# A change to a kernel

A Trainium2 kernel in raw Bass. Each change is traced through the code before it is run; then its result is given, and at the end why.

## The inputs

From the reference program:

~~~python
D_MODEL = 1024
BATCH = 1
SEQ = 256
DEPTH = 2
MIX_WIDTH = D_MODEL
SSD_HEADS = 8
SSD_HEAD_DIM = 64
SSD_INNER = SSD_HEADS * SSD_HEAD_DIM
SSD_GROUPS = 2
SSD_STATE = 128
SSD_CONV = 4
SSD_CHUNK = 256
SSD_XBC = SSD_INNER + 2 * SSD_GROUPS * SSD_STATE
SC_HEADS = 4
SC_HEAD_DIM = 64
SC_WIDTH = SC_HEADS * SC_HEAD_DIM
SC_CONV = 3
NSA_HEADS = 4
NSA_HEAD_DIM = 64
NSA_WIDTH = NSA_HEADS * NSA_HEAD_DIM
NSA_KV = NSA_HEAD_DIM
CMP_BLOCK = 32
CMP_STRIDE = 16
CMP_HIDDEN = 128
SEL_BLOCK = 64
SEL_TOPK = 16
SEL_LOCAL = 2
WINDOW = 512
Q_BLOCK = 128
ROPE_THETA = 10000.0
D_FF = 2752
FFN_CONV = 3
EPS = 1e-6
NEG = -1e30
FORCE = 1e9
IN_SIZES = (SSD_INNER, SSD_XBC, SSD_HEADS, SC_WIDTH, SC_WIDTH, SC_WIDTH, NSA_WIDTH,
            NSA_KV, NSA_KV, NSA_KV, NSA_KV, NSA_KV, NSA_KV, 3 * NSA_HEADS)
N_IN = sum(IN_SIZES)
GRID_W = 64
CTX_LEN = 256
N_MIXERS = 4
N_MOD = 9
D_FF_2 = 2816
ROPE_BASE = 10000.0
ROPE_DIM = 64
NEG_INF = -1e30
MLA_HEADS = 8
MLA_Q_RANK = 512
MLA_NOPE = 128
def setup_inputs(seed=0):
    out = dict(first_inputs(seed))
    for name, value in second_inputs(seed + 1).items():
        if name != "x":
            out[name + "_2"] = value
    return out
def setup_inputs(seed=0):
    import zlib
    import numpy as np
    out = dict(_drawn_inputs(seed))
    spreads = {}
    factors = {'ssd_d': 5.875,
     'ssd_norm_w': 3.509,
     'cmp_k_pos': 8.0,
     'cmp_v_pos': 8.0,
     'ffn_norm_w': 3.17,
     'ffn_conv_b': 3.16,
     'final_norm_w': 2.776,
     'mod_b_2': 2.872,
     'norm_g_2': 8.0,
     'final_norm_g_2': 2.802,
     'mla_q_norm_2': 8.0,
     'mla_kv_norm_2': 8.0,
     'swa_sink_2': 8.0}
    for name, (base, spread) in spreads.items():
        noise = np.random.default_rng([zlib.crc32(name.encode()), seed]).standard_normal(out[name].shape)
        drawn = base * np.exp(spread * noise) if base else spread * noise
        out[name] = jnp.asarray(drawn.astype(out[name].dtype))
    for name, factor in factors.items():
        out[name] = (out[name] * factor).astype(out[name].dtype)
    return out
~~~

## The kernel

This version passes the check below. Parts that the changes do not touch are left out, as marked.

~~~python
from contextlib import ExitStack
import concourse.bass as bass
import numpy as np
from concourse import mybir
F32 = mybir.dt.float32
F32R = mybir.dt.float32r
ALU = mybir.AluOpType
ACT = mybir.ActivationFunctionType
AXX = mybir.AxisListType.X
P = 128
DM = 1024
KD = DM // P
T = 256
# ... lines 14 to 22 left out
CMP_BLOCK, CMP_STRIDE, N_CMP = 32, 16, 15
# ... lines 24 to 29 left out
MLA_HEADS, SWA_HEADS, SWA_KV = 8, 16, 4
# ... lines 31 to 49 left out
WIDTH = {name: width for name, _, width in STAGES}
# ... lines 51 to 66 left out
for _name, _count, _ in STAGES:
# ... lines 68 to 107 left out
for _k, (_name, _n, _) in enumerate(ORDER):
# ... lines 109 to 127 left out
CONSTS, CONST_W = table([("ident", P), ("tri", 2 * T), ("rot", P), ("cos1", T), ("sin1", T), ("cos2", T), ("sin2", T),
# ... lines 129 to 137 left out
class Chain:
    def __init__(self, eng, sem):
        self.eng, self.sem, self.n = eng, sem, 0
    def __call__(self, ins):
        self.n += 1
        ins.then_inc(self.sem, 1)
        self.eng.wait_ge(self.sem, self.n)
# ... lines 145 to 173 left out
def two_blocks(nc, xT, ctxT, params_d, consts_d, weights, out_d):
    ctx = ExitStack()
    with ctx:
# ... lines 177 to 185 left out
        def S(name):
            if name not in sems:
                sems[name] = ctx.enter_context(nc.semaphore(name))
            return sems[name]
# ... lines 190 to 227 left out
        A = bytes_at[0]
# ... lines 229 to 248 left out
        swr = sb("swr", [P, 2, 2 * T], at=A)
# ... lines 250 to 260 left out
        bank = [ctx.enter_context(nc.psum_tensor(f"bank{b}", [P, 512], F32)) for b in range(8)]
# ... lines 262 to 264 left out
        def con(name, a=0, b=None):
            at, w = CONSTS[name]
            return consts[:, at + a:at + (w if b is None else b)]
# ... lines 268 to 271 left out
        ident = con("ident")
# ... lines 273 to 282 left out
        lat_lo = [sb(f"lat_lo{i}", [P, 3, 512], F32R, at=H + 16384 * i + 10240) for i in range(2)]
        key_rope, at = region(6 * 512, 512)
        pairs = []
        for _ in range(2):
            qn, at = region(at, 2, 512)
            qr, at = region(at, 512)
            qrot, at = region(at, T)
            kn, at = region(at, 2, 512)
            vv, at = region(at, 4, T)
            pairs.append((qn, qr, qrot, kn, vv))
        lat, _ = region(7 * 512 + 3840, 6, 512)
        swP = sb("swP", [P, 2, 2, 512], at=M)
        swPT = sb("swPT", [P, 2, 2, 512], at=M + 8192)
        sq_q, at = region(KD * 2 * T, 8, T)
        sq_qrot, at = region(at, 8, T)
        sq_k, at = region(at, SWA_KV, 512)
        sq_v, at = region(at, 4, T)
        def latent_low(k):
# ... lines 301 to 308 stand in the diff
        def h_of(N):
            return h_wide if N > T else h_thin
        def raw_of(k, shifted=False):
            if k == KD - 1:
                return raw_end if shifted else raw_last
            return [x[:, k, :] for x in raw_in]
        def hidden(half, N):
            return half[:, :].rearrange("p (n t) -> p n t", t=N)
        def mod(l, c, k, s):
            q = (l * N_MOD + c) * KD + k
            return modT[:, q, s:s + 1]
        def ctx_scaled(k):
            return sil[:, k % 2, k // 2 % 2 * T:k // 2 % 2 * T + T]
        def part_bank(m, s):
            return bank[6] if (m, s) == (KD - 2, 1) else bank[4] if s else bank[4 + m % 2]
        mla_out_bank = bank[2][:, :]
        swa_out_bank = bank[0][:, 0:T]
        def out_bank(m):
            return bank[(0, 2, 3, 4, 5, 6, 0, 2)[m]]
        def token_sum(b):
            return bank[7][:, 4 * b:4 * b + 4]
        rstd_spread = bank[7][:, T:2 * T]
        def head_sum(b):
            return bank[1][:, 4 * b:4 * b + 4]
        head_rstd = bank[1][:, T:2 * T]
        def in_bank(j):
            return bank[(j + 1) % 2 if j < 9 else 0]
        halves = (slice(0, 64), slice(64, P))
        def compressed(u):
            return bank[1][:, 0:2 * N_CMP] if u else bank[2][:, T:T + 2 * N_CMP]
        def nsa_unit(u):
            i, b = u // 2, u % 2
# ... lines 341 to 346 stand in the diff
        @block.sync
        def _(sp):
            for q in (0, 2, 3):
                sp.dma_start(res[:, 2 * q:2 * q + 2, 0:T], xT[:, 2 * q:2 * q + 2, :]).then_inc(S(f"x_in{q}"), 16)
            sp.sem_inc(S("raw_free"), RAW)
            for k, (name, n, width) in enumerate(ORDER):
                if (name, n) == ("l0_in", IN_ORDER[3]):
                    sp.dma_start(params[:, KD:PARAM_W], params_d[:, KD:PARAM_W]).then_inc(S("params_in"), 16)
                if (name, n) == ("l0_in", IN_ORDER[4]):
                    sp.dma_start(consts[:, P:CONST_W], consts_d[:, P:CONST_W]).then_inc(S("consts_in"), 16)
                if (name, n) == ("l0_out", 0):
                    sp.dma_start(res[:, :, T:2 * T], ctxT).then_inc(S("ctx_in"), 16)
                sp.wait_ge(S("raw_free"), k + 1)
                slot = raw_slot(name, n)
                src = weights[name][n]
                if name == "mod":
                    src = weights[name][n * P:(n + 1) * P].rearrange("q p k -> q (p k)")
# ... lines 364 to 372 left out
        def _(pool):
# ... lines 374 to 402 left out
        def _(pe):
            tally = Tally()
            take = tally.take
            def mm(out, lhsT, rhs, start, stop):
                return nc.tensor.matmul(out, lhsT, rhs, start=start, stop=stop, skip_group_check=True)
# ... lines 408 to 435 left out
            def cols(w, a, n=P):
                return both(w, slice(None), slice(a, a + n))
# ... lines 438 to 450 left out
            def keep_clock(n):
                for _ in range(n):
# ... lines 453 to 488 left out
            def norm_by_stream():
# ... lines 490 to 492 left out
                def one(s):
                    at = slice(s * T, (s + 1) * T)
# ... lines 495 to 501 left out
            def first_norm():
# ... lines 503 to 505 left out
                def one(_):
# ... lines 507 to 523 left out
            def first_panels(name, order, ready, sums, sums_at=4):
                ws = {}
                for s in order:
                    at = slice(s * T, (s + 1) * T)
                    for n in range(2):
                        for k in range(KD):
# ... lines 530 to 533 left out
                            for half in range(2):
                                last = mm3(bank[2 * n + half][:, at], cols(ws[n], (half * KD + k) * P),
                                           both(h_wide, slice(None), k, at), k == 0, k == KD - 1)
# ... lines 537 to 540 left out
            def project_by_stream(name, ready):
# ... lines 542 to 544 left out
                for n in range(KD // 2):
                    w = panel(name, n)
                    for s, at in ((0, slice(0, T)), (1, slice(T, 2 * T))) if n == KD // 2 - 1 else ((0, slice(0, 2 * T)),):
                        for t in range(2):
# ... lines 549 to 554 left out
                            for k in range(0 if m else MLA_OUT_BEGUN, KD):
                                if m == 0:
                                    ready(k)
                                last = mm3(o[:, at], cols(w, (t * KD + k) * P), both(h, slice(None), k, at),
# ... lines 559 to 566 left out
            def down_by_stream(name, mid_base):
# ... lines 568 to 570 left out
                def tile(m, w, k, at, s=0):
                    return mm3(part_bank(m, s)[:, at], cols(w, k * P), both(f, slice(None), k, at), k == 0, k == HALF_FF - 1)
                ws = []
                for m in range(KD):
# ... lines 575 to 577 left out
                    for k in range(HALF_FF):
                        if m == 0 and k in (0, HALF_FF - 1):
                            pe.wait_ge(S("ff_mid"), mid_base + HALF_FF - (0 if k else 1))
                        last = tile(m, ws[m], k, slice(0, 2 * T if m < KD - 2 else T))
                    last.then_inc(S("panels_used" if m < KD - 2 else "part_done"), 1)
                for m in (KD - 2, KD - 1):
                    if m == KD - 1:
                        pe.wait_ge(S("res_done"), b + KD - 1)
                    for k in range(HALF_FF):
                        last = tile(m, ws[m], k, slice(T, 2 * T), 1)
# ... lines 588 to 591 left out
            def project(name, N, ready):
                b = take("res_done", KD)
                h = h_of(N)
                for n in range(KD // 2):
                    w = panel(name, n)
                    for t in range(2):
# ... lines 598 to 600 left out
                        for k in range(0 if m else SWA_OUT_BEGUN, KD):
                            if m == 0:
                                ready(k)
                            last = mm3(bank[4 + t][:, 0:N] if m else swa_out_bank, cols(w, (t * KD + k) * P),
                                       both(h, slice(None), k), k == 0, k == KD - 1)
                        last.then_inc(S("panels_used" if t else "half_panel"), 1)
            def down(name, N, mid_base):
# ... lines 608 to 611 left out
                for n in [panel_at(name, step) for step in range(KD * per)]:
# ... lines 613 to 616 left out
                    for k in range(HALF_FF):
# ... lines 618 to 622 left out
                        else:
                            last = mm3(bank[4 + m % 2][:, 0:N], cols(w, k * P), both(f, slice(None), at), *edges)
                    last.then_inc(S("panels_used"), 1)
            def up(name, count, N, sem, ready=None, first=0):
                b = take(sem, count)
                h = h_of(N)
                for n in range(first, count):
                    w = panel(name, n)
                    if n >= 2:
                        pe.wait_ge(S(sem), b + n - 1)
                    for half in range(2):
                        o = bank[2 * (n % 2) + half][:, 0:N]
                        for k in range(KD):
                            if ready and n == half == 0:
                                ready(k)
                            last = mm3(o, cols(w, (half * KD + k) * P), both(h, slice(None), k), k == 0, k == KD - 1)
# ... lines 639 to 694 left out
            def mixers(l):
# ... lines 696 to 703 left out
                for k in range(KD):
# ... lines 705 to 709 left out
                    for tb in range(2):
                        o, x = bank[2 + tb][:, 0:T], both(h, slice(None), k, slice(tb * P, (tb + 1) * P))
# ... lines 712 to 754 left out
                def in_steps(a, b):
                    for i in range(a, b):
# ... lines 757 to 761 left out
                        last = mm3(in_bank(j)[:, t * T:(t + 1) * T], cols(held[0], (t * KD + k) * P),
                                   both(h, slice(None), k), k == 0, k == KD - 1)
# ... lines 764 to 776 left out
                for i, t in enumerate((U_KCVC, U_KS, U_Q, U_Q + 1)):
                    last = mm(bank[2 + i // 2][:, (i % 2) * T:(i % 2 + 1) * T], con("rot"), U[:, t, PAD:UW], True, True)
# ... lines 779 to 785 left out
                tri = con("tri").rearrange("p (b t) -> p b t", b=2)
# ... lines 787 to 801 left out
                for i in range(CMP_BLOCK // 2):
                    for c in range(2):
                        rows, at = 64 * c + 32 * (i % 2), (16 * c + i) * N_CMP
                        last = mm(bank[6][rows:rows + 32, 0:P], tpos[:, at:at + 32], ws[c][:, i * P:(i + 1) * P], i < 2, i >= 14)
# ... lines 806 to 808 left out
                def scores(u):
                    i, _, qs, W = nsa_unit(u)
# ... lines 811 to 816 left out
                    for r in range(2):
                        for h2, rows in enumerate(halves):
                            mm(bank[2 + h2][:, r * W:(r + 1) * W], krq[rows, 2 + i, qs], krq[rows, r ^ h2, 0:W], True, True)
# ... lines 820 to 856 left out
                def head_pair(t):
# ... lines 858 to 861 left out
                    for kb, to, at in ((0, slice(0, T), slice(0, T)), (1, slice(P, T), slice(T, 384))):
                        for h2, rows in enumerate(halves):
                            hh = 2 * t + h2
                            last = mm(o[rows, to], xdt[:, kb, hh * 64:(hh + 1) * 64], p[:, h2, at], kb == 0, kb == 1)
                    last.then_inc(S("ssd_y"), 1)
                def flips(u):
                    _, b, _, _ = nsa_unit(u)
# ... lines 869 to 883 left out
                def product(u):
                    _, b, _, _ = nsa_unit(u)
                    pe.wait_ge(S("nsa_turned"), n0 + u + 1)
                    o = bank[6 + u % 2]
                    for h2, rows in enumerate(halves):
                        mm(o[rows, 0:P], vc[:, :], nPCT[0:N_CMP, h2, :], True, False)
                    for c in range(2 * b + 2):
                        branch, kb = divmod(c, b + 1)
                        for h2, rows in enumerate(halves):
                            last = mm(o[rows, 0:P], tm[:, kb, 8 + 64 * branch:72 + 64 * branch],
# ... lines 894 to 898 left out
                def out_part(n, ks):
                    for t in range(2):
                        for k in ks:
# ... lines 902 to 906 left out
                            last = mm3(out_bank(2 * n + t)[:, 0:T], cols(ws[n], (t * KD + k) * P), both(h, slice(None), k),
# ... lines 908 to 978 left out
            for i, n in ((2, 1), (3, 3)):
                w = panel("mla_down", n)
                pe.wait_ge(S("lat_evac"), i - 1)
                for t in range(2 if n < 3 else 1):
                    for k in range(KD):
                        last = mm3(bank[2 * (i % 2) + t][:, :], cols(w, (t * KD + k) * P), both(h, slice(None), k),
                                   k == 0, k == KD - 1)
                last.then_inc(S("panels_used"), 1)
            b, a, c = take("norm_sq", 4), take("sq_added", 2), take("rms_done", 1)
            pe.wait_ge(S("rms_done"), c)
            pe.wait_ge(S("norm_sq"), b + 4)
            pe.wait_ge(S("sq_added"), a + 2)
            for b4 in range(4):
                blk = slice(b4 * P, (b4 + 1) * P)
                mm(bank[7][:, 4 * b4:4 * b4 + 4], sq_sum[:, blk], inv[512][:, 0:4], True, False)
                last = mm(bank[7][:, 4 * b4:4 * b4 + 4], sq[:, 1, blk], inv[512][:, 0:4], False, True)
            last.then_inc(S("norm_sum"), 1)
            pe.wait_ge(S("lat_evac"), 4)
            mm(bank[4][:, 0:T], con("rot"), key_rope[:, 0:T], True, True).then_inc(S("rotated"), 1)
# ... lines 998 to 1005 stand in the diff
                for k in range(K):
                    wh, wl = cols(w, at0 + k * P)
                    mm(o, wh, lat_hi[:, src + k, :], k == 0, False)
                    mm(o, wl, lat_hi[:, src + k, :], False, False)
                for k in range(K):
                    if p == 0 and t in (0, 4):
                        pe.wait_ge(S("q_low" if t else "kv_low"), k + 1)
                    last = mm(o, cols(w, at0 + k * P)[0], latent_low(src + k), False, k == K - 1)
                return last
            def pair_keys(p):
                w = panel(f"mla_pair{p}", 1)
                if p == 0:
# ... lines 1018 to 1025 stand in the diff
                        b4 = 2 * (t - 2) + tb
                        o, blk = pair_bank(p, t)[:, tb * T:(tb + 1) * T], slice(b4 * P, (b4 + 1) * P)
                        for k in range(2):
                            wh, wl = cols(w, 512 + k * T, T)
                            mm(o, lat_hi[:, 4 + k, blk], wh, k == 0, False)
                            mm(o, lat_hi[:, 4 + k, blk], wl, False, False)
                            last = mm(o, latent_low(4 + k)[:, blk], wh, False, k == 1)
                    last.then_inc(S("pair_tile" if t == 2 else "panels_used"), 1)
            def pair_queries(p, scores=None):
                w = panel(f"mla_pair{p}", 0)
                if p == 0:
                    pe.wait_ge(S("q_high"), 4)
                for t in range(4, 7):
# ... lines 1039 to 1048 stand in the diff
                if u:
                    pe.wait_ge(S("lat_max"), u)
                if b == 0:
                    pe.wait_ge(S("pair_rope"), p + 1)
                for h2 in range(2):
                    mm(bank[h2][:, 0:W], qn[:, h2, q], kn[:, h2, 2 * T - W:2 * T], True, False)
                if b < 2:
                    for h2, rows in enumerate(halves):
                        mm(bank[h2][:, 0:T], qrot[rows, q], key_rope[rows, 0:T], False, False)
                for h2, rows in enumerate(halves):
                    last = mm(bank[h2][:, W - T:W], qr[rows, q], key_rope[rows, T:2 * T], False, True)
                last.then_inc(S("lat_scored"), 1)
            def lat_flips(u):
                W = lat_unit(u)[3]
                for h2 in range(2):
                    pe.wait_ge(S("lat_probs"), 2 * u + h2 + 1)
                    if u:
                        pe.wait_ge(S("lat_turned"), 2 * u + h2 - 1)
# ... lines 1067 to 1070 left out
            def lat_products(u):
                p, b, _, W = lat_unit(u)
                vv, nk = pairs[p % 2][4], W // P
# ... lines 1074 to 1080 left out
                last.then_inc(S("lat_prod"), 1)
            def mla_out_ready(k):
                pe.wait_ge(S("lat_low"), 4 * (k // 2) + 4)
            def mla_out_begin(a, b):
                w = panel("mla_o", 0)
                for k in range(a, b):
                    mla_out_ready(k)
                    mm3(mla_out_bank, cols(w, k * P), both(h, slice(None), k), k == 0, False)
            pair_keys(0)
            pair_queries(0)
            pair_keys(1)
            pe.wait_ge(S("key_rope"), 1)
            lat_scores(0)
            pair_queries(1, lambda: lat_scores(1))
            for u in range(16):
                lat_flips(u)
                if u >= 14:
# ... lines 1098 to 1105 stand in the diff
                    pair_queries(u // 4 + 1)
            sums = project_by_stream("mla_o", mla_out_ready)
# ... lines 1108 to 1119 stand in the diff
                if u == 0:
                    pe.wait_ge(S("swa_evac"), 6)
                    pe.wait_ge(S("swa_rope"), 4)
                elif u >= 2:
                    pe.wait_ge(S("swa_max"), u - 1)
                if u == 12:
                    pe.wait_ge(S("swa_rope"), 5)
                for a, x in ((0, sq_qrot), (T, sq_q)):
                    for h2, rows in enumerate(heads):
                        last = mm(bank[2 * (u % 2) + h2][:, a:a + T], x[rows, i, q],
                                  sq_k[rows, i // 4 * 2 + (i // 2 % 2 ^ h2), a:a + T], True, True)
                last.then_inc(S("swa_scored"), 1)
            for n in range(7):
                w = panel_part("swa_qkv", n, 0)
                if 2 <= n <= 4:
                    pe.wait_ge(S("swa_evac"), n - 1)
                if n == 0:
                    for k in range(KD):
# ... lines 1138 to 1140 left out
                        for t in range(2):
                            last = mm3(bank[0][:, t * T:(t + 1) * T], cols(w, (t * KD + k) * P),
                                       both(h, slice(None), k, slice(0, T)), k == t == 0, k == KD - 1)
                        if k == 4:
                            sums(1)
                for t in range(2) if n else ():
                    if n < 4:
                        for k in range(KD):
                            if n == 1 and t == 0 and k == KD // 2:
                                panel("swa_qkv", n)
                            last = mm3(bank[n % 2][:, t * T:(t + 1) * T], cols(w, (t * KD + k) * P),
                                       both(h, slice(None), k, slice(0, T)), k == 0, k == KD - 1)
                    elif n < 6:
                        if t:
                            continue
                        for k in range(KD):
                            if n == 4:
                                ready(1, k)
                            last = mm3(bank[2 * (n % 2)][:, :], cols(w, k * P), both(h, slice(None), k),
                                       k == 0, k == KD - 1)
                    else:
                        for tb in range(2):
                            c = 2 * t + tb
                            if c == 2:
                                swa_scores(0)
                                swa_scores(1)
                            elif c == 3:
                                swa_scores(2)
# ... lines 1169 to 1182 stand in the diff
                        pe.wait_ge(S("swa_turned"), 2 * u + h2 - 1)
                    pe.wait_ge(S("swa_probs"), 2 * u + h2 + 1)
                    for c in range(4):
                        last = nc.tensor.transpose(bank[4 + h2][:, c * P:(c + 1) * P],
                                                   swP[:, u % 2, h2, c * P:(c + 1) * P], ident)
                    last.then_inc(S("swa_flips"), 1)
            def swa_products(u):
                i, _, _, heads = swa_unit(u)
                pe.wait_ge(S("swa_turned"), 2 * u + 2)
                if u == 0:
                    pe.wait_ge(S("swa_evac"), 7)
                elif u >= 2:
                    pe.wait_ge(S("swa_low"), u - 1)
                for c in range(4):
                    for h2, rows in enumerate(heads):
                        last = mm(bank[6 + u % 2][rows, 0:P], sq_v[:, c, i // 2 * 64:(i // 2 + 1) * 64],
                                  swPT[:, u % 2, h2, c * P:(c + 1) * P], c == 0, c == 3)
# ... lines 1200 to 1202 left out
            def swa_out_begin(a, b):
                w = panel("swa_o", 0)
                for k in range(a, b):
                    swa_out_ready(k)
                    mm3(swa_out_bank, cols(w, k * P), both(h_thin, slice(None), k), k == 0, False)
# ... lines 1208 to 1223 left out
        def _(act):
# ... lines 1225 to 1277 left out
            def second_high(i):
                part, half = divmod(i, 2)
                s = half_slot("l1_in", 1)
                if part == 0:
# ... lines 1282 to 1284 left out
                    at = slice(half * KD // 2 * P, (half + 1) * KD // 2 * P)
                    run(w_hi[s][:, at], raw[raw_slot("l1_in", 1)][:, at], ACT.Copy)
                else:
                    if half == 0:
                        act.wait_ge(S(f"landed{raw_slot('l1_in', 2)}"), landed_value("l1_in", 2))
                    ks = slice(half * KD // 2, (half + 1) * KD // 2)
# ... lines 1291 to 1294 left out
            def res_square(N, layers=False):
# ... lines 1296 to 1298 left out
                one, _ = square_apart(KD, lambda k: res[:, k, 0:N], N, 7)
# ... lines 1300 to 1333 left out
            def enter(after, tools, shift, first=True, x_done=None, c_half=None):
                _, part, root = tools
                b = take("norm_scaled", 2 * KD)
                def tile(n):
                    s, k = divmod(n, KD)
                    at = slice(s * T, (s + 1) * T)
# ... lines 1340 to 1374 left out
            def first_input():
                slot, s = raw_slot("l0_in", 0), half_slot("l0_in", 0)
                for i in range(4):
# ... lines 1378 to 1382 left out
                    at = slice(*FRONT[i])
# ... lines 1384 to 1533 left out
            def mixers(l):
# ... lines 1535 to 1578 left out
                def condition(i):
                    if l == 0:
                        rows = cond[:, :, :].rearrange("p s (q k) -> p s q k", k=KD)
                        act.wait_ge(S("cond_spread"), i + 1)
                        for j in range(4):
                            k, s = divmod(4 * i + j, 2)
                            last = run(rows[:, s, :, k], bank[7][:, j * P:(j + 1) * P], ACT.Silu, scale=float(DM))
# ... lines 1586 to 1654 left out
                def copies(u):
                    W = nsa_unit(u)[3]
# ... lines 1657 to 1663 left out
                def out(u):
                    i, _, qs, _ = nsa_unit(u)
                    act.wait_ge(S("nsa_prod"), n0 + u + 1)
                    run(nsa_y[:, i, qs], bank[6 + u % 2][:, 0:P], ACT.Copy).then_inc(S("nsa_out"), 1)
# ... lines 1668 to 1670 left out
                square_y, _ = square_apart(4, lambda k: yss[:, k, :], T, 1)
# ... lines 1672 to 1742 left out
            square_q, _ = square_apart(4, lambda k: bank[2 - k // 2 * 2 + k % 2][:, :], 2 * T, 7)
# ... lines 1744 to 1762 left out
            panel_done("mla_down", 3)
            run(key_rope, bank[2][:, :], ACT.Copy).then_inc(S("lat_evac"), 1)
            high("mla_pair0", 0)
            act.wait_ge(S("norm_sum"), take("norm_sum", 0))
            run(q_scale[:, 0, :], bank[7][:, 0:16].rearrange("p (b c) -> p b c", b=4)[:, :, 0], ACT.Sqrt,
                bias=eps[:, :]).then_inc(S("rms_done"), 1)
            def pair_evac(p, tiles):
                qn, qr, qrot, kn, vv = pairs[p % 2]
                dst = [kn[:, 0, :], kn[:, 1, :], vv[:, 0:2, :], vv[:, 2:4, :], qn[:, 0, :], qn[:, 1, :], qr]
                for t in tiles:
                    if t in (3, 6):
                        panel_done(f"mla_pair{p}", 1 if t == 3 else 0)
                    else:
                        act.wait_ge(S("pair_tile"), 5 * p + t + (1 if t < 3 else 0))
                    src = pair_bank(p, t)[:, :]
                    if t in (2, 3):
                        src = src.rearrange("p (a t) -> p a t", a=2)
# ... lines 1780 to 1785 stand in the diff
                _, b, _, W = lat_unit(u)
                s = stat[:, u % 2, :]
                act.wait_ge(S("lat_max"), u + 1)
                p = latP[:, u % 2, h2, 0:W]
                run(p, p, ACT.Exp, bias=s[:, 2 + h2:3 + h2], scale=q_scale[:, 1, b:b + 1],
                    accum_out=s[:, 4 + h2:5 + h2]).then_inc(S("lat_exp"), 1)
            def lat_copy(u, h2):
                W = lat_unit(u)[3]
                if u:
                    act.wait_ge(S("lat_prod"), u)
                act.wait_ge(S("lat_flips"), 2 * u + h2 + 1)
                run(latPT[:, h2, 0:W], bank[4 + h2][:, 0:W], ACT.Copy).then_inc(S("lat_turned"), 1)
            def lat_exps(u):
                lat_exp(u, 0)
                lat_exp(u, 1)
            def lat_high(u):
                p, _, q, _ = lat_unit(u)
# ... lines 1803 to 1805 left out
            pair_evac(0, range(7))
            pair_evac(1, range(4))
            lat_exps(0)
            pair_evac(1, (4,))
            lat_exps(1)
            pair_evac(1, (5, 6))
            for u in range(16):
# ... lines 1813 to 1819 left out
                if u in (4, 8):
                    lat_exps(u + 2)
                    pair_evac(u // 4 + 1, range(7))
                if u in (9, 10):
                    high("mla_o", u - 9)
            lat_high(15)
            tools = square_by_stream()
            for n in range(3):
                high(*(("mla_o", n + 2) if n < 2 else ("m0b_up0", 0)))
                tools[0](2 * n)
                tools[0](2 * n + 1)
            enter("m0b_up0", tools, (0, 6), first=False)
            ffn2_wide("m0b", "m1a_up0", (1, 0))
            def swa_panel(n):
                panel_done("swa_qkv", n)
                if n < 4:
                    last = run(sq_q[:, 2 * n:2 * n + 2, :], bank[n % 2][:, :].rearrange("p (a t) -> p a t", a=2), ACT.Copy)
                elif n < 6:
                    last = run(sq_k[:, 2 * (n - 4), :], bank[2 * (n % 2)][:, :], ACT.Copy)
                else:
                    for t in range(2):
# ... lines 1841 to 1846 stand in the diff
            for n in range(2, 6):
                swa_panel(n)
            nc.scalar.preload_act_table(ACT.Exp)
            def swa_exps(u):
                s = stat[:, u % 2, :]
                act.wait_ge(S("swa_max"), u + 1)
                if u >= 2:
                    act.wait_ge(S("swa_flips"), 2 * u - 2)
                for h2 in range(2):
                    run(swP[:, u % 2, h2, :], swS[:, u % 2, h2, :], ACT.Exp, bias=s[:, 2 + h2:3 + h2], scale=0.125,
                        accum_out=s[:, 4 + h2:5 + h2])
                run(s[:, 6:8], s[:, 12:14], ACT.Exp).then_inc(S("swa_exp"), 1)
            def swa_copies(u):
                for h2 in range(2):
                    act.wait_ge(S("swa_flips"), 2 * u + h2 + 1)
                    if u >= 2:
                        act.wait_ge(S("swa_prod"), u - 1)
                    run(swPT[:, u % 2, h2, :], bank[4 + h2][:, :], ACT.Copy).then_inc(S("swa_turned"), 1)
            def swa_high(u):
                i, _, q, _ = swa_unit(u)
# ... lines 1867 to 1882 left out
        def _(dve):
# ... lines 1884 to 1895 left out
            def front_low(name, i):
# ... lines 1897 to 1902 left out
                s, at = half_slot(name, 0), slice(*FRONT_HALVES[i])
# ... lines 1904 to 1955 left out
            def mod_gain(l, j):
                q = (l * N_MOD + 3 * j + 1) * KD
                g = par("mod_norm", (3 * l + j) * KD, (3 * l + j + 1) * KD).unsqueeze(2).to_broadcast([P, KD, 2])
# ... lines 1959 to 2001 left out
            def enter(after, gate_of, gain, shift, landed, first=True, x_done=None, c_half=None):
# ... lines 2003 to 2005 left out
                def add(k, s):
                    at = slice(s * T, (s + 1) * T)
# ... lines 2008 to 2013 left out
                def scaled(n):
                    s, k = divmod(n, KD)
                    at = slice(s * T, (s + 1) * T)
                    V.scalar_tensor_tensor(normed_f[:, k, at], res[:, k, at], gain(k, s), rstd[:, at], ALU.mult,
                                           ALU.mult).then_inc(S("norm_scaled"), 1)
                def split_low(n):
                    s, k = divmod(n, KD)
                    at = slice(s * T, (s + 1) * T)
# ... lines 2022 to 2059 left out
            def normed(K, N, src, dst, gain, sem):
                rms(K, N)
                for k in range(K):
                    V.scalar_tensor_tensor(dst(k), src(k), gain(k), rstd[:, 0:N], ALU.mult,
                                           ALU.mult).then_inc(S(sem), 1)
# ... lines 2065 to 2102 left out
            def ffn1(l, after):
# ... lines 2104 to 2134 left out
                def tile(n, ahead):
# ... lines 2136 to 2141 left out
                    else:
                        r = rstd[:, 0:T].unsqueeze(1).to_broadcast([P, 2, T])
# ... lines 2144 to 2178 left out
            def down_to_streams(name, after):
# ... lines 2180 to 2183 left out
                def split_low(n):
                    k, at = n % KD, slice(T, 2 * T) if n < KD else slice(0, T)
# ... lines 2186 to 2317 left out
            def rope(out, x, rot, cos, sin, n, sem, work):
                r = work[:, 0, 0:n * T].rearrange("p (a t) -> p a t", a=n)
                c = cos.unsqueeze(1).to_broadcast([P, n, T]) if n > 1 else cos.unsqueeze(1)
                s = sin.unsqueeze(1).to_broadcast([P, n, T]) if n > 1 else sin.unsqueeze(1)
                link(V.tensor_tensor(r, rot, s, ALU.mult))
                x2 = work[:, 1, 0:n * T].rearrange("p (a t) -> p a t", a=n)
                link(V.tensor_tensor(x2, x, c, ALU.mult))
                V.tensor_tensor(out, r, x2, ALU.add).then_inc(S(sem), 1)
                dve.wait_ge(S(sem), take(sem, 1) + 1)
            def mixers(l):
# ... lines 2328 to 2341 left out
                def dt_biased():
                    dve.wait_ge(S("in_evac"), e + 1)
                    b2 = par(f"dt_bias{l}").unsqueeze(1).to_broadcast([P, 2, HEADS])
                    link(V.tensor_tensor(x.rearrange("p (b h) -> p b h", b=2), tm[:, :, 0:HEADS], b2, ALU.add))
                    V.scalar_tensor_tensor(dtw[:, 0, :], x, -1.0, x, ALU.mult, ALU.max).then_inc(S("dt_raw"), 1)
                def dt_soft():
# ... lines 2348 to 2358 left out
                    e2 = ea[:, :].unsqueeze(1).to_broadcast([P, 2, HEADS])
# ... lines 2360 to 2364 left out
                def turned(x, bank_at):
                    r = bank[bank_at][:, :].rearrange("p (a t) -> p a t", a=2)
                    sin = turns[:, 0, :].unsqueeze(1).to_broadcast([P, 2, T])
                    cos = turns[:, 1, :].unsqueeze(1).to_broadcast([P, 2, T])
# ... lines 2369 to 2373 left out
                def turning():
                    dve.wait_ge(S("consts_in"), 16)
                    V.tensor_tensor(turns[:, 0, :], con("sin1"), rstd_of, ALU.mult)
                    link(V.tensor_tensor(turns[:, 1, :], con("cos1"), rstd_of, ALU.mult))
                def queries():
                    rs, xs = turned(U[:, U_Q:U_Q + 2, PAD:UW], 3)
                    link(V.tensor_tensor(krq[:, 2:4, :], rs, xs, ALU.add))
                def keys():
                    dve.wait_ge(S("rotated"), l + 1)
                    rs, xs = turned(U[:, U_KCVC:U_KS + 1:2, PAD:UW], 2)
# ... lines 2384 to 2394 left out
                def key_tiles(rs, xs):
# ... lines 2396 to 2399 left out
                    for c, kv in enumerate((kvr, kvv)):
                        tok = kv[:, :].rearrange("p (n j) -> p j n", j=CMP_STRIDE)
                        for half in range(2):
                            i = slice(8 * half, 8 * half + 8)
                            ps = par(f"pos{l}", 16 * c, 16 * c + 16)[:, i].unsqueeze(2).to_broadcast([P, 8, N_CMP])
# ... lines 2405 to 2431 left out
                def scale_in(j):
                    n = IN_ORDER[j]
                    panel_done(f"l{l}_in", n)
                    x = (rstd_squared if j == 9 else rstd_of).unsqueeze(1).to_broadcast([P, 2, T])
# ... lines 2436 to 2474 left out
                for h2, rows in enumerate(halves):
                    V.tensor_copy(kc[rows, h2, :], bank[6][rows, 160:160 + N_CMP])
# ... lines 2477 to 2484 left out
                causal = con("causal").rearrange("p (b t) -> p b t", b=2)
                cadd = con("cmp_add").rearrange("p (b t) -> p b t", b=2)
                keep = con("cmp_keep").rearrange("p (b t) -> p b t", b=2)
                tri = con("tri").rearrange("p (b t) -> p b t", b=2)
# ... lines 2489 to 2501 left out
                def probs(u):
                    dve.wait_ge(S("nsa_exp"), n0 + u + 1)
                    s, q, W = stat[:, u % 2, :], u % 2, nsa_unit(u)[3]
                    i, b, _, _ = nsa_unit(u)
# ... lines 2506 to 2525 left out
                def mats(t):
                    dve.wait_ge(S("ssd_exp"), d + t + 1)
                    p = decays[t % 2][:, :, :]
                    c = cbT[:, t // 2, :].unsqueeze(1).to_broadcast([P, 2, 384])
                    V.tensor_tensor(p, p, c, ALU.mult).then_inc(S("ssd_mat"), 1)
                def out(t):
                    dve.wait_ge(S("ssd_y"), d + t + 1)
                    if t == 2:
                        dve.wait_ge(S("in_evac"), e + 9)
                    link(V.scalar_tensor_tensor(yss[:, t, :], xc[:, t, :], par(f"d_skip{l}", t, t + 1),
                                                bank[6 + t % 2][:, 0:T], ALU.mult, ALU.add))
                    V.tensor_tensor(yss[:, t, :], yss[:, t, :], U[:, U_Z + t, PAD:UW], ALU.mult).then_inc(S("ssd_out"), 1)
# ... lines 2538 to 2545 left out
                for tb in range(2):
                    dve.wait_ge(S("x_turned"), 2 * l + tb + 1)
                    d8 = dt.rearrange("p (b h) -> p b h", b=2)[:, tb, :].unsqueeze(2).to_broadcast([P, HEADS, 64])
# ... lines 2549 to 2613 left out
            low("mla_pair0", 1)
            panel_done("mla_down", 3)
            def latent_split(k, hi, n, sem):
                dve.wait_ge(S(hi), n + 1)
                V.tensor_tensor(latent_low(k), lat[:, k, :], lat_hi[:, k, :].bitcast(F32), ALU.subtract).then_inc(S(sem), 1)
            for k in range(2):
                latent_split(4 + k, "kv_high", k, "kv_low")
            low("mla_pair0", 0)
            for k in range(4):
                latent_split(k, "q_high", k, "q_low")
            dve.wait_ge(S("rotated"), LAYERS + 1)
            rope(key_rope[:, 0:T].unsqueeze(1), key_rope[:, 0:T].unsqueeze(1), bank[4][:, 0:T].unsqueeze(1), con("cos2"),
                 con("sin2"), 1, "key_rope", sq)
            dve.wait_ge(S("rms_done"), take("rms_done", 1) + 1)
            link(V.reciprocal(q_scale[:, 0, :], q_scale[:, 0, :]))
            V.tensor_scalar(q_scale[:, 1, :], q_scale[:, 0, :], 192 ** -0.5, None, ALU.mult)
            V.tensor_scalar(q_scale[:, 2, :], q_scale[:, 0, :], -(192 ** -0.5), None, ALU.mult)
# ... lines 2631 to 2638 stand in the diff
                dve.wait_ge(S("lat_scored"), u + 1)
                s = stat[:, u % 2, :]
                for h2 in range(2):
                    ins = V.tensor_tensor_reduce(latP[:, u % 2, h2, 0:W], bank[h2][:, 0:W], sq_sum[:, 0:W], 1.0, -3e38,
                                                 ALU.add, ALU.max, s[:, h2:h2 + 1])
                link(ins)
                V.tensor_scalar(s[:, 2:4], s[:, 0:2], q_scale[:, 2, b:b + 1], None, ALU.mult).then_inc(S("lat_max"), 1)
            def lat_probs(u):
                W = lat_unit(u)[3]
                dve.wait_ge(S("lat_exp"), 2 * u + 2)
                s = stat[:, u % 2, :]
                link(V.reciprocal(s[:, 6:8], s[:, 4:6]))
                for h2 in range(2):
                    p = latP[:, u % 2, h2, 0:W]
                    V.tensor_scalar(p, p, s[:, 6 + h2:7 + h2], None, ALU.mult).then_inc(S("lat_probs"), 1)
            def lat_low(u):
                p, _, q, _ = lat_unit(u)
# ... lines 2656 to 2659 left out
            pair_rope(0)
# ... lines 2661 to 2664 left out
            for u in range(16):
# ... lines 2666 to 2674 left out
                if u in (0, 5, 9):
                    pair_rope(u // 4 + 1)
            lat_low(15)
            hp = take("half_panel", KD // 2 - 1)
            for n in range(KD // 2 - 1):
                dve.wait_ge(S("half_panel"), hp + n + 1)
                add_tile(2 * n, 2 * T, (0, 5), None if n else mla_out_bank)
                panel_done("mla_o", n)
                add_tile(2 * n + 1, 2 * T, (0, 5))
                low(*(("mla_o", n + 2) if n < 2 else ("m0b_up0", 0)))
            parts = take("part_done", 3)
            def landed(k, s):
                if s and k == KD - 1:
                    panel_done("mla_o", KD // 2 - 1)
                else:
                    dve.wait_ge(S("part_done"), parts + 2 * s + k - (KD - 2) + 1)
            enter("m0b_up0", (0, 5), lambda k, s: mod(0, 7, k, s), (0, 6), landed, first=False)
# ... lines 2692 to 2708 stand in the diff
                link(V.tensor_tensor(xs, plain[:, :, 0:T], con("cos2").unsqueeze(1).to_broadcast([P, 2, T]), ALU.mult))
                V.tensor_tensor(swapped[low_rows, :, 0:T], rs[high_rows, :, :], xs[high_rows, :, :], ALU.add)
                V.tensor_tensor(swapped[high_rows, :, 0:T], rs[low_rows, :, :], xs[low_rows, :, :], ALU.add)
                V.tensor_tensor(plain[:, :, 0:T], rs, xs, ALU.add).then_inc(S("swa_rope"), 1)
                dve.wait_ge(S("swa_rope"), take("swa_rope", 1) + 1)
            for n in range(4, 6):
                low("swa_qkv", n)
                swa_rope(n - 4)
            window = con("window").rearrange("p (b t) -> p b t", b=2)
            V.tensor_copy(sq[:, :, 0:T], window)
            link(V.memset(sq[:, :, T:2 * T], 0.0))
            swa_rope(2)
            low("swa_qkv", 6)
            swa_keys()
            low("swa_o", 0)
            swa_rope(3)
            def swa_max(u):
                i, b, _, _ = swa_unit(u)
# ... lines 2727 to 2743 left out
            def swa_low(u):
                i, _, q, _ = swa_unit(u)
# ... lines 2746 to 2786 left out
def constants():
# ... lines 2788 to 2796 left out
    put("rot", (i[:, None] ^ 32) == i[None, :])
# ... lines 2798 to 2818 left out
def kernel(**inputs):
# ... lines 2820 to 2826 left out
    def rows(v):
# ... lines 2828 to 2833 left out
    for l in range(LAYERS):
# ... lines 2835 to 2851 left out
        put(f"dt_bias{l}", rows(a["ssd_dt_bias"][l]))
        put(f"a_log{l}", rows(a["ssd_a_log"][l]))
# ... lines 2854 to 2881 left out
    put("sink", rows(a["swa_sink_2"][0]))
# ... lines 2883 to 2887 left out
    for p in range(4):
        hs = (2 * p, 2 * p + 1)
        qn = [uq[:, :, x, :128].transpose(1, 0, 2).reshape(P, -1) for x in hs]
        qr = [np.concatenate([uq[:, :, x, 128:] for x in hs], -1).transpose(1, 0, 2).reshape(P, -1)]
        kn = [ukv[:, :, x, :128].transpose(1, 0, 2).reshape(P, -1) for x in hs]
        vv = [np.concatenate([ukv[:, :, x, 128:] for x in hs], -1).transpose(1, 0, 2).reshape(P, -1)]
        panels.append(np.concatenate(qn + qr, axis=1))
# ... lines 2895 to 2907 left out
    for name, count, width, _ in STREAM:
# ... lines 2909 to 2913 left out
    two_blocks(nc, t["x"], t["ctx"], t["params"], t["consts"], {n: t["w_" + n] for n, _, _, _ in STREAM}, out)
# ... lines 2915 to 2917 left out
~~~

## The check

Each version is built for the chip and then run in the instruction-level simulator with its race detector on. The run must end, and the outputs must be finite and agree with the reference within bounds. A version can fail by a data race, a semaphore race, a deadlock, NaN or inf, wrong values, a read of memory that it has not written, or a refusal by the build. The simulator fills memory that was never written with NaN and refuses most reads of bytes that still belong to an earlier tile.

## Change 1, to the kernel above

~~~diff
--- before.py
+++ after.py
@@ -301,8 +301,8 @@
             return lat_lo[k // 3][:, k % 3, :]
         def pair_bank(p, t):
             return bank[2 + (7 * p + t) % 2]
-        def rot_bank(p):
-            return pair_bank(p, 6) if p else bank[5]
+        def pair_turned(p):
+            return pairs[p % 2][2]
         def lat_unit(u):
             p, b = u // 4, u % 4
             return p, b, slice(b * P, (b + 1) * P), 512 if b < 2 else T
@@ -341,6 +341,10 @@
             return i, b, slice(b * P, (b + 1) * P), (b + 1) * P
         def swa_unit(u):
             return u // 2, u % 2, slice(u % 2 * P, (u % 2 + 1) * P), halves
+        def swapped_rows(queue, out, x, sem):
+            for to in range(4):
+                a, b = slice(32 * to, 32 * to + 32), slice(32 * (to ^ 1), 32 * (to ^ 1) + 32)
+                queue.dma_start(out(a), x(b)).then_inc(S(sem), 16)
         def streams(n):
             return [(s, s * T) for s in range(n // T)]
         block = ctx.enter_context(nc.Block())
@@ -998,8 +1002,6 @@
             def tile_free(p, t):
                 if 7 * p + t >= 2:
                     pe.wait_ge(S("pair_evac"), 7 * p + t - 1)
-                if p >= 2 and t == 1:
-                    pe.wait_ge(S("pair_rope"), p)
             def pair_tile(p, t, w, K, at0, src):
                 tile_free(p, t)
                 o = pair_bank(p, t)[:, :]
@@ -1018,8 +1020,6 @@
                     pe.wait_ge(S("kv_high"), 2)
                 for t in range(2):
                     pair_tile(p, t, w, 2, t * T, 4).then_inc(S("pair_tile"), 1)
-                    if p == 1 and t == 0:
-                        pair_rot(0)
                 for t in range(2, 4):
                     tile_free(p, t)
                     for tb in range(2):
@@ -1039,10 +1039,6 @@
                     pair_tile(p, t, w, 4, (t - 4) * 512, 0).then_inc(S("pair_tile" if t < 6 else "panels_used"), 1)
                     if scores and t == 4:
                         scores()
-            def pair_rot(p):
-                _, qr, _, _, _ = pairs[p % 2]
-                pe.wait_ge(S("pair_evac"), 7 * p + 7)
-                mm(rot_bank(p)[:, 0:T], con("rot"), qr[:, 0:T], True, True).then_inc(S("pair_rot"), 1)
             def lat_scores(u):
                 p, b, q, W = lat_unit(u)
                 qn, qr, qrot, kn, _ = pairs[p % 2]
@@ -1098,8 +1094,6 @@
                     mla_out_begin(*((0, 2) if u == 14 else (2, MLA_OUT_BEGUN)))
                 if u + 2 < 16:
                     lat_scores(u + 2)
-                if u in (0, 5, 9):
-                    pair_rot(u // 4 + 1)
                 lat_products(u)
                 if u in (4, 8):
                     pair_keys(u // 4 + 1)
@@ -1108,12 +1102,9 @@
             sums = ffn2_wide("m0b", sums)
             sums = ffn2_wide("m1a", sums)
             ready = stream_input((0, 1))
-            def rotate(g):
-                if g >= 2:
-                    pe.wait_ge(S("swa_rope"), g - 1)
+            def rotate_keys():
                 for t in range(2):
-                    turn = mm(bank[4 + g % 2][:, t * T:(t + 1) * T], con("rot"),
-                              sq_q[:, 2 * g + t, :] if g < 4 else sq_k[:, 2 * t, 0:T], True, True)
+                    turn = mm(bank[4][:, t * T:(t + 1) * T], con("rot"), sq_k[:, 2 * t, 0:T], True, True)
                 turn.then_inc(S("swa_rot"), 1)
             def swa_scores(u):
                 i, _, q, heads = swa_unit(u)
@@ -1169,14 +1160,11 @@
                             for k in range(KD):
                                 if c == 0 and k == 2:
                                     pe.wait_ge(S("swa_evac"), 6)
-                                    rotate(4)
+                                    rotate_keys()
                                 last = mm3(bank[6 + t][:, tb * T:(tb + 1) * T],
                                            both(h, slice(None), k, slice(c * P, (c + 1) * P)), cols(w, k * T, T),
                                            k == 0, k == KD - 1)
                 last.then_inc(S("panels_used"), 1)
-                if 2 <= n <= 5:
-                    pe.wait_ge(S("swa_evac"), n - 1)
-                    rotate(n - 2)
             def swa_flips(u):
                 for h2 in range(2):
                     if u:
@@ -1780,6 +1768,9 @@
                     run(dst[t], src, ACT.Copy).then_inc(S("pair_evac"), 1)
                     if t == 3 and p < 3:
                         high(f"mla_pair{p + 1}", 1)
+                    if t == 6:
+                        act.wait_ge(S("pair_evac"), 7 * p + 7)
+                        swapped_rows(act, lambda rows: pair_turned(p)[rows, :], lambda rows: qr[rows, 0:T], f"pair_swapped{p % 2}")
                     if t == 6 and p < 3:
                         high(f"mla_pair{p + 1}", 0)
             def lat_exp(u, h2):
@@ -1841,6 +1832,10 @@
                         last = run(sq_v[:, 2 * t:2 * t + 2, :], bank[6 + t][:, :].rearrange("p (a t) -> p a t", a=2),
                                    ACT.Copy)
                 last.then_inc(S("swa_evac"), 1)
+                if n < 4:
+                    act.wait_ge(S("swa_evac"), n + 1)
+                    swapped_rows(act, lambda rows: sq_qrot[rows, 2 * n:2 * n + 2, :],
+                                 lambda rows: sq_q[rows, 2 * n:2 * n + 2, :], f"swa_swapped{n}")
                 if n < 6:
                     high(*(("swa_qkv", n + 2) if n < 5 else ("swa_o", 0)))
             ffn2_wide("m1a", "swa_qkv", (1, 3), x_done=lambda: swa_panel(0), c_half=lambda: swa_panel(1))
@@ -2631,8 +2626,8 @@
             link(V.memset(sq_sum[:, :], 0.0))
             def pair_rope(p):
                 qn, qr, qrot, kn, vv = pairs[p % 2]
-                dve.wait_ge(S("pair_rot"), p + 1)
-                rope(qrot.unsqueeze(1), qr[:, 0:T].unsqueeze(1), rot_bank(p)[:, 0:T].unsqueeze(1), con("cos2"),
+                dve.wait_ge(S(f"pair_swapped{p % 2}"), 64 * (p // 2 + 1))
+                rope(qrot.unsqueeze(1), qr[:, 0:T].unsqueeze(1), qrot.unsqueeze(1), con("cos2"),
                      con("sin2"), 1, "pair_rope", sq)
             def lat_max(u):
                 _, b, _, W = lat_unit(u)
@@ -2692,17 +2687,16 @@
             ffn2_wide("m0b", 0, 8, "m1a_up0", (1, 0))
             ffn2_wide("m1a", 1, 2, "swa_qkv", (1, 3), x_done=lambda: low("swa_qkv", 2), c_half=lambda: low("swa_qkv", 3))
             def swa_rope(g):
-                dve.wait_ge(S("swa_rot"), g + 1)
-                rot = bank[4 + g % 2][:, :].rearrange("p (a t) -> p a t", a=2)
-                rope(sq_qrot[:, 2 * g:2 * g + 2, :], sq_q[:, 2 * g:2 * g + 2, :], rot, con("cos2"), con("sin2"), 2,
-                     "swa_rope", swr)
+                dve.wait_ge(S(f"swa_swapped{g}"), 64)
+                turned = sq_qrot[:, 2 * g:2 * g + 2, :]
+                rope(turned, sq_q[:, 2 * g:2 * g + 2, :], turned, con("cos2"), con("sin2"), 2, "swa_rope", swr)
             def swa_keys():
                 low_rows, high_rows = halves
                 plain, swapped = sq_k[:, 0:SWA_KV:2, :], sq_k[:, 1:SWA_KV:2, :]
                 dve.wait_ge(S("swa_evac"), 6)
                 V.tensor_copy(swapped[low_rows, :, T:2 * T], plain[high_rows, :, T:2 * T])
                 V.tensor_copy(swapped[high_rows, :, T:2 * T], plain[low_rows, :, T:2 * T])
-                dve.wait_ge(S("swa_rot"), 5)
+                dve.wait_ge(S("swa_rot"), 1)
                 rot = bank[4][:, :].rearrange("p (a t) -> p a t", a=2)
                 rs, xs = (swr[:, i, :].rearrange("p (a t) -> p a t", a=2) for i in range(2))
                 V.tensor_tensor(rs, rot, con("sin2").unsqueeze(1).to_broadcast([P, 2, T]), ALU.mult)
~~~

### Trace

1. The hunks, in order.
 - `rot_bank` goes; `pair_turned(p)` returns `pairs[p % 2][2]`, which is `qrot`.
 - `swapped_rows` is new: four DMAs of 32 partitions, 16 increments each.
 - `tile_free` loses its wait on `pair_rope`. `pair_rot` and its calls go (bank 5 for p=0, bank 2/3 otherwise, semaphore `pair_rot`).
 - `rotate(g)` shrinks to `rotate_keys()` on bank 4. The calls after n=2..5 go, with their waits on `swa_evac` and `swa_rope`.
 - ACT: after tile 6 of each pair, DMAs `qr` to `qrot` (`pair_swapped0/1`); after `swa_panel` 0..3, DMAs `sq_q` to `sq_qrot` (`swa_swapped0..3`).
 - DVE: `pair_rope` and `swa_rope` read the swapped copy in place; `swa_keys` waits for `swa_rot` 1.

2. Is the permutation the same? The constant is `(i[:, None] ^ 32) == i[None, :]`, so output row i holds row i^32. The DMA takes `to` = 0,1,2,3 from blocks 1,0,3,2: rows 0-31 get 32-63, rows 96-127 get 64-95. That is i^32 for all 128 rows, and any sign sits in the unchanged `sin2`.

3. Operands. `qrot` is `region(at, T)` and the source is `qr[rows, 0:T]`: [32, 256] on both sides. For SWA both are [32, 2, 256]. All four come from `region`, so no cast shows; the body of `region` is left out. Partitions step only in dim 0. A DMA issued from ACT is HWDGE, legal for a plain SBUF copy. On DVE, `rot` moves from PSUM to SBUF; all operands start at partition 0, so no quadrant differs.

4. RAW into the DMA. Tile 6 increments `pair_evac`, and each pair adds 7: p=0 ends at 7, p=1 at 14 (its tiles still go 0-3, 4, 5-6), p=3 at 28. `act.wait_ge(S("pair_evac"), 7 * p + 7)` therefore waits for exactly that copy. In SWA, `swa_evac` is n+1 after panel n, and ACT waits for n+1. Both sources are complete at issue.

5. Can the four DMAs sharing one semaphore pass a wait early? The Trainium skill's DMA page warns that partial completions of several transfers can fill a count. Here 4 x 16 = 64, and the wait is for the full 64. `pair_swapped0` is waited at 64 for p=0 and 128 for p=2; `pair_swapped1` likewise for p=1 and 3. Could p=2 fill p=0's 64? ACT issues p=2 at u=4 after `lat_exps(6)`, which waits for `lat_max` 7; DVE produces that after `pair_rope(0)`. So the first 64 was already consumed. For p=3 at u=8, `lat_exps(10)` waits for `lat_max` 11, after `pair_rope(1)` at u=0. Each `swa_swapped` is used once.

6. In-place `rope`. `link(V.tensor_tensor(r, rot, s, ALU.mult))` reads `rot` and waits for completion through `Chain`; x2 is linked as well; only then is `out`, the same bytes, written. The final add is waited on by `dve.wait_ge(S(sem), ...)`. No overlap of read and write remains.

7. WAR on `qrot`. The PE reads `qrot` only for b < 2: units 0,1 for p=0 and 4,5 for p=1. The p=2 DMA follows `lat_max` 7, hence `lat_scored` 7; the p=3 DMA follows `lat_scored` 11. Both are past the last reads.

8. Does the earlier write hit an older tenant? Region offsets in fp32 elements: `key_rope` 3072-3584; pair 0 3584-7424 with `qrot` 5120-5376; pair 1 7424-11264 with `qrot` 8960-9216. `lat` is `region(7 * 512 + 3840, 6, 512)`, 7424-10496, so `lat[3]` (8960-9472) lies under pair 1's `qrot`. Its DVE read is `latent_split(3, "q_high", 3, "q_low")`. The PE waits for `q_low` up to 4 in tile 4 of pair 0, and ACT issues the p=1 DMA after pair 1's tile 6. The read is over by then. Pair 0's `qrot` overlies only tenants from before, and the DMA follows seven pair-0 tiles that need all the `mla_down` work; the definitions of older tenants are left out.

9. Same question for `sq_qrot`: `sq_q` is 4096-6144, `sq_qrot` 6144-8192. Panels 0 and 1 now write `sq_qrot` during `enter`, while the second stream is still being normalised. `swa_panel(0)` starts with `panel_done("swa_qkv", 0)`, and the PE reaches that panel after every matmul of `down_by_stream`, so FFN hidden tiles that may lie there have been read. Whether `normed_f` reaches past 4096 is left out, but the region's start at `KD * 2 * T` is exactly its 8 x 512 elements. No printed line puts a live buffer at 6144.

10. Waits removed in the pair part. The wait on `pair_rope` guarded tile (p,1) in the bank of the old rotation: for p=2, `pair_bank(1,6)` is bank 3 and tile (2,1) is bank 3. With no rotation there, `pair_evac` 7p+t-1 = 14 covers the previous tile. Does the PE still know all evacuations of pair p? `lat_scores` with b=0 waits for `pair_rope` p+1, which follows the DMAs, which follow `pair_evac` 7p+7. For `mla_out_begin` at u=14 into bank 2, unit 12 has already waited for `pair_rope` 4, hence `pair_evac` 28.

11. Waits removed in SWA. n=4 reuses bank 0 and keeps `swa_evac` 3; n=5 uses bank 2, not panel 3's bank 1. Bank 1 is rewritten by `swa_scores(0)`, which waits for `swa_evac` 6. `rotate_keys` writes bank 4, whose last user was part m=7 stream 1; its DVE add precedes the norm of stream 1, and `ready(1, k)` at n=4 waits for that. Flips reuse bank 4 after `swa_probs`, behind scores that wait for `swa_rope` 4, which includes `swa_keys`. Closed.

12. Counts. `swa_rot` now gets 1 and is waited for at 1. `swa_rope` still rises rope 0, 1, 2, keys, rope 3: 4 for u=0 and 5 for u=12. `pair_rope` reaches 4. `swr` at `A`: `swa_rope(0)` now sees ACT after panel 0, the point the old chain (`swa_evac` 1, then rotate) also saw, and it still follows `low("swa_qkv", 4)`. Other tenants of `A` are left out.

13. Deadlock? `pair_rope(0)` needs ACT through tile 6 of pair 0, which needs `q_low` and `low("mla_pair0", 0)`, both earlier on DVE. `pair_rope(2)` at DVE u=5 needs ACT u=4 and PE u=4; PE waits for it only in `lat_scores(8)` at u=6. `pair_rope(3)` at u=9 precedes `lat_scores(12)` at u=10. `swa_rope(3)` needs panel 3, whose low half DVE issues in `c_half`. No cycle. Semaphores grow by six and lose one; the total cannot be formed.

14. Weighing. No fault follows from the printed lines. The riskiest access is the early DMA into `sq_qrot` during `enter`, closed for PE readers by `panel_done("swa_qkv", 0)`; what remains is an unseen tenant or the semaphore total. The forecast is that the version passes.

Verdict before the run: it passes the check (chance of passing: 83 in 100).

### Result

The version passed the check. It also gave the right result on a Trainium2 chip.

## Why change 1 passed

A near version failed with a semaphore race:

~~~text
SemaphoreRace: DVE (I-23220) waits for semaphore $226 swa_swapped >= 64, which can be met by Activation (I-18458) (incremented it to 16), Activation (I-18459) (incremented it to 32), Activation (I-18460) (incremented it to 48), Activation (I-18461) (incremented it to 64) and also by Activation (I-18496) (incremented it to 144), Activation (I-18497) (incremented it to 160), Activation (I-18498) (incremented it to 176), Activation (I-18499) (incremented it to 192): on hardware the wait may pass after either.
~~~

From that version to this one:

~~~diff
--- before.py
+++ after.py
@@ -1771,5 +1771,5 @@
                     if t == 6:
                         act.wait_ge(S("pair_evac"), 7 * p + 7)
-                        swapped_rows(act, lambda rows: pair_turned(p)[rows, :], lambda rows: qr[rows, 0:T], "pair_swapped")
+                        swapped_rows(act, lambda rows: pair_turned(p)[rows, :], lambda rows: qr[rows, 0:T], f"pair_swapped{p % 2}")
                     if t == 6 and p < 3:
                         high(f"mla_pair{p + 1}", 0)
@@ -1836,5 +1836,5 @@
                     act.wait_ge(S("swa_evac"), n + 1)
                     swapped_rows(act, lambda rows: sq_qrot[rows, 2 * n:2 * n + 2, :],
-                                 lambda rows: sq_q[rows, 2 * n:2 * n + 2, :], "swa_swapped")
+                                 lambda rows: sq_q[rows, 2 * n:2 * n + 2, :], f"swa_swapped{n}")
                 if n < 6:
                     high(*(("swa_qkv", n + 2) if n < 5 else ("swa_o", 0)))
@@ -2627,5 +2627,5 @@
             def pair_rope(p):
                 qn, qr, qrot, kn, vv = pairs[p % 2]
-                dve.wait_ge(S("pair_swapped"), 64 * (p + 1))
+                dve.wait_ge(S(f"pair_swapped{p % 2}"), 64 * (p // 2 + 1))
                 rope(qrot.unsqueeze(1), qr[:, 0:T].unsqueeze(1), qrot.unsqueeze(1), con("cos2"),
                      con("sin2"), 1, "pair_rope", sq)
@@ -2688,5 +2688,5 @@
             ffn2_wide("m1a", 1, 2, "swa_qkv", (1, 3), x_done=lambda: low("swa_qkv", 2), c_half=lambda: low("swa_qkv", 3))
             def swa_rope(g):
-                dve.wait_ge(S("swa_swapped"), 64 * (g + 1))
+                dve.wait_ge(S(f"swa_swapped{g}"), 64)
                 turned = sq_qrot[:, 2 * g:2 * g + 2, :]
                 rope(turned, sq_q[:, 2 * g:2 * g + 2, :], turned, con("cos2"), con("sin2"), 2, "swa_rope", swr)
~~~

The easiest place to break is the handover from four ACT-queue DMAs to the in-place `rope`. An early pass would read `sq_qrot` before the copy landed, and the late copy would then overwrite the rotated result.

It holds because `swa_swapped{g}` receives only panel g's 4 x 16 = 64 increments, and `dve.wait_ge(S(f"swa_swapped{g}"), 64)` needs all of them.

The near version put all four panels on `swa_swapped`. The message shows DVE (I-23220), waiting for 64, met by I-18458 to I-18461 (16 to 64) and also by I-18496 to I-18499 (144 to 192). By count the latter are the third group, likely panel 2. The printed ACT waits between groups include `panel_done` and `swa_evac`, and none is for an earlier DMA, so several groups can be in flight.

The Trainium skill's DMA page states the rule: two DMAs in flight on one semaphore can fill each other's count, so each in-flight slot needs its own.

For the pairs, two names alternate. Reuse is ordered: the p=2 DMAs follow `lat_exps(6)`, which waits for `lat_max` 7, after `pair_rope(0)`. The message names no pair semaphore. In the near version `lat_scores(0)` waits for `pair_rope` 1, so `lat_exps(0)` already ordered p=0 before p=1.

The trace in hindsight. The forecast was right. Step 5 decided it: it asked whether grouped DMAs could fill a count early, and closed the pairs with `lat_max` 7 and 11 and SWA with one semaphore per panel.

Step 6 closed the in-place read and write through `link`. Steps 8, 9 and 12 left older tenants at `qrot`, `sq_qrot` and `A` open, and step 13 the semaphore total. The pass settles these for the checker, and the right result on a chip supports them there. Step 2 took the signs in `sin2` from unseen lines, step 3 the dtype in `region`, and step 11 the order behind `ready(1, k)`. The values agreed and no race was reported.

To carry over. When a matmul result is replaced by DMA groups that one engine issues without waiting for earlier ones, and each group is waited for separately, check that each group in flight has its own semaphore and that its wait needs the group's full count. A cumulative threshold on a shared semaphore does not by itself identify which group landed; reuse needs the later increments ordered after the earlier wait or after the increments that wait counted.
